# A change to a kernel

A Trainium2 kernel in raw Bass. Each change is traced through the code before it is run; then its result is given, and at the end why.

## The inputs

From the reference program:

~~~python
D_MODEL = 1024
BATCH = 1
SEQ = 256
DEPTH = 2
HEAD_DIM = 64
CONV_CH = 512
CONV_K = 3
FOX_HEADS = 8
FOX_WIDTH = FOX_HEADS * HEAD_DIM
EVEN_IN = 3 * CONV_CH + 3 * FOX_WIDTH + FOX_HEADS
Q_BLOCK = 128
NSA_GROUPS = 4
NSA_HPG = 4
NSA_HEADS = NSA_GROUPS * NSA_HPG
NSA_WIDTH = NSA_HEADS * HEAD_DIM
NSA_KV = NSA_GROUPS * HEAD_DIM
CMP_LEN = 32
CMP_STRIDE = 16
SLC_LEN = 64
SLC_TOPN = 16
WINDOW = 512
SLC_QCHUNK = 16
ODD_IN = NSA_WIDTH + 6 * NSA_KV + 3 * NSA_HEADS
REL_BUCKETS = 32
REL_MAX_DIST = 128
PEER_HEADS = 8
PEER_NKEYS = 128
PEER_EXPERTS = PEER_NKEYS * PEER_NKEYS
PEER_QDIM = 128
PEER_TOPK = 16
PEER_CHUNK = 128
N_EVEN = (DEPTH + 1) // 2
N_ODD = DEPTH // 2
EPS = 1e-6
NEG_INF = -1e30
FORCE_SCORE = 1e6
N_HEADS = D_MODEL // HEAD_DIM
SWA_Q_HEADS = N_HEADS // 2
SWA_KV_HEADS = max(1, SWA_Q_HEADS // 4)
MOBA_HEADS = N_HEADS - SWA_Q_HEADS
SWA_WIDTH = SWA_Q_HEADS * HEAD_DIM
SWA_KV_WIDTH = SWA_KV_HEADS * HEAD_DIM
MOBA_WIDTH = MOBA_HEADS * HEAD_DIM
def setup_inputs(seed=0):
    out = dict(first_inputs(seed))
    for name, value in second_inputs(seed + 1).items():
        if name != "x":
            out[name + "_2"] = value
    return out
def setup_inputs(seed=0):
    import zlib
    import numpy as np
    out = dict(_drawn_inputs(seed))
    spreads = {}
    factors = {'ada_b': 3.166,
     'even_q_g': 8.0,
     'even_k_g': 8.0,
     'odd_b_gate': 48.79,
     'odd_q_g': 8.0,
     'odd_k_g': 8.0,
     'odd_cmp_pos': 4.393,
     'ada_b_2': 2.764,
     'mix_b_in_2': 5.7,
     'attn_sinks_2': 4.736,
     'group_gain_2': 8.207,
     'rel_table': 4.234}
    for name, (base, spread) in spreads.items():
        noise = np.random.default_rng([zlib.crc32(name.encode()), seed]).standard_normal(out[name].shape)
        drawn = base * np.exp(spread * noise) if base else spread * noise
        out[name] = jnp.asarray(drawn.astype(out[name].dtype))
    for name, factor in factors.items():
        out[name] = (out[name] * factor).astype(out[name].dtype)
    return out
~~~

## The kernel

This version passes the check below. Parts that the changes do not touch are left out, as marked.

~~~python
import math
from contextlib import ExitStack
import numpy as np
import concourse.bass as bass
from concourse import mybir
F32 = mybir.dt.float32
F32R = mybir.dt.float32r
U32 = mybir.dt.uint32
ALU = mybir.AluOpType
ACT = mybir.ActivationFunctionType
AX = mybir.AxisListType
P = 128
S = 256
TT = S // P
# ... lines 15 to 18 left out
EPS = 1e-6
BIG = 1e30
FMAX = 3.0e38
UNIT = 1024
SLOTS = 4
FF = 2816
NF = FF // P
NE = 128
PH = 8
TOPK = 16
NCMP = 15
CMP_LEN = 32
# ... lines 31 to 37 stand in the diff
EARLY = 6 * KD
NVEC = 30
TW = 384
_COLS = [("ident", P), ("ones", P), ("bd", P), ("iota", P), ("cmask", TW), ("rowmask", 1),
         ("adab", NVEC * KD), ("norm", 4 * KD), ("pre", 6 * KD), ("post", 6 * KD),
         ("convw", 12), ("bf", 1), ("fqg", 1), ("fkg", 1), ("nqg", 1), ("nkg", 3),
         ("pos", 2 * CMP_LEN), ("w2", 2 * P), ("keys", 2 * NE), ("bgate", 48),
         ("mixb", 2 * 13), ("gain", 2 * KD), ("sinks", 2 * 8)]
COL = {}
_at = 0
for _n, _w in _COLS:
    COL[_n] = (_at, _w)
    _at += _w
NPAR = _at
TAB = {"rel": (0, 16), "rel2": (16, 16), "hot": (32, 512), "mask": (544, 512), "mask2": (1056, 512)}
# ... lines 53 to 64 left out
def program(nc, xT, par, tab, vrow, cond, ada, stream, outT, upto=None):
# ... lines 66 to 79 left out
    split_no = {ph: i for i, ph in enumerate(p for p in PHASES if p[:3] in ("pee", "ffn"))}
# ... lines 81 to 85 left out
    with ExitStack() as ctx:
# ... lines 87 to 90 left out
        def over(name, other, shape, at=0, dt=F32R):
            return nc.alloc_sbuf_tensor_at(name, shape, dt, offset=place[other] + 4 * at)
# ... lines 93 to 97 left out
        ps = [ctx.enter_context(nc.psum_tensor(f"ps{i}", [P, 512], F32)) for i in range(8)]
# ... lines 99 to 105 left out
        small = sb("small", [P, 64])
        arena = sb("arena", [P, NE, S])
        score = sb("score", [P, TT, 16, NE])
        whi = sb("unit_high", [P, 2, UNIT], F32R)
        pick = sb("pick", [P, 7, NE])
        flat = arena[:].rearrange("p a b -> p (a b)")
# ... lines 112 to 120 left out
        ident, ones, bd, iota = pc("ident"), pc("ones"), pc("bd"), pc("iota")
        eps = small[:, 0:1]
# ... lines 123 to 129 left out
        v_sb = cut(4 * TT * 2 * P).rearrange("p (a b) -> p a b", b=P)
# ... lines 131 to 143 left out
        gates = cut(TT * 48).rearrange("p (a b) -> p a b", a=TT)
        gsum = cut(TT * 48).rearrange("p (a b) -> p a b", a=TT)
# ... lines 146 to 168 left out
        adaw = score[:].rearrange("p a g n -> p (a g n)").rearrange("p (a n) -> p a n", a=SLOTS)
# ... lines 170 to 172 left out
        hparts = over("hidden_parts", "arena", [P, 2, NF, S], sum_at)
        cut(2 * NF * S)
        assert used[0] <= ffn_at
        vsum = small[:, 40:64].rearrange("p (v k) -> p v k", k=KD)
        r_sv = pick[:, 0:2, :].rearrange("p a b -> p (a b)").rearrange("p (g k) -> p g k", g=16)
        r_si = sb("r_si", [P, 16, TOPK], U32)
        r_sif = pick[:, 2:4, :].rearrange("p a b -> p (a b)").rearrange("p (g k) -> p g k", g=16)
        r_cv = pick[:, 4, :].rearrange("p (g k) -> p g k", g=PH)
        r_ci = sb("r_ci", [P, PH, TOPK], U32)
        r_ab = sb("r_ab", [P, 2, NE], U32)
        r_abf = pick[:, 5:7, :]
        r_out = sb("r_out", [P, TT, 3, NE])
        r_outT = sb("r_outT", [P, 3, S])
        r_sum = small[:, 8:16]
        r_rec = small[:, 16:24]
# ... lines 188 to 195 stand in the diff
        xhi = over("expert_x_high", "x", [P, KD, S])
        xlo = over("expert_x_low", "hT", [P, KD, S])
        wlo = over("unit_low", "ring", [P, SLOTS, UNIT])
        xparts = over("norm_parts", "score", [P, 2, KD, S])
        ahi = over("expert_high", "pick", [P, 2, S])
        alo = over("expert_low", "r_out", [P, 2, S])
        ysb = flat[:, NE * S - TT * D:].rearrange("p (t n) -> p t n", t=TT)
        pq = stat
        passed = sem("passed")
        params_in = sem("params_in")
        loaded = [sem(f"unit_loaded{s}") for s in range(SLOTS)]
# ... lines 207 to 266 left out
        gelu_ready = sem("gelu_ready")
# ... lines 268 to 270 left out
        routeT_ready = sem("routeT_ready")
        routeT_read = sem("routeT_read")
        column_ready = sem("column_ready")
        gates_split = sem("gates_split")
        ones_ready = sem("ones_ready")
        unit_mult = sem("unit_mult")
        x_saved = sem("x_saved")
        x_back = sem("x_back")
        hot_ready = sem("hot_ready")
        hot2_ready = sem("hot2_ready")
        g_ready = sem("g_ready")
        g_read = sem("g_read")
# ... lines 283 to 296 left out
        def wait_unit(pe, unit, it=0, per=0):
# ... lines 298 to 300 left out
        def wait_used(eng, unit, it=0, per=0):
# ... lines 302 to 307 left out
        def _(sp):
            sp.dma_start(cond_early, cond[0:1, 0:D].to_broadcast([P, D])).then_inc(c_in, 16)
# ... lines 310 to 320 left out
            with sp.Fori(1, rounds) as i:
# ... lines 322 to 331 left out
        def _(pe):
            def products(out, unit, rhs, it=0, per=0, m=P, h_from=None):
                w = slot_of(unit)
                wait_unit(pe, unit, it, per)
                for kt in range(KD):
                    if h_from is not None:
                        pe.wait_ge(h_ready, h_from + kt + 1)
                    mm = pe.matmul(out, w[:, kt, 0:m], rhs(kt), start=(kt == 0), stop=(kt == KD - 1))
                mm.then_inc(unit_done, 1)
            def products_split(out, unit, n, xh, xl, it=0, per=0, x_from=None):
                hi, lo = (w.rearrange("p (k n) -> p k n", k=KD) for w in parts_of(unit, n))
                pe.wait_ge(wlo_ready, it * per + (n + 1))
                for kt in range(KD):
# ... lines 345 to 348 left out
                    mm = pe.matmul(out, lo[:, kt, :], xh[:, kt, :], start=False, stop=(kt == KD - 1))
                mm.then_inc(unit_done, 1)
            def products_t(bank, unit, n=P, it=0, per=0, brow=None):
                w = slot_of(unit)
                wait_unit(pe, unit, it, per)
                for tt in range(TT):
                    out = bank[:, tt * n:(tt + 1) * n]
                    for kt in range(KD):
                        mm = pe.matmul(out, hT[:, kt, tt * P:(tt + 1) * P], w[:, kt, 0:n],
                                       start=(kt == 0), stop=(kt == KD - 1 and brow is None))
                    if brow is not None:
                        mm = pe.matmul(out, ones[0:1, :], brow, start=False, stop=True)
                mm.then_inc(unit_done, 1)
            def sum_squares(no):
                for kt in range(KD):
                    pe.wait_ge(sq_ready, 4 * no + kt // 2 + 1)
                    mm = pe.matmul(ps[0][:, 0:S], ones, sq[:, kt, :], start=(kt == 0), stop=(kt == KD - 1))
                mm.then_inc(ss_ready, 1)
# ... lines 367 to 370 left out
            def scores(g, k, inst):
                pe.wait_ge(neg_ready, g + k + 1)
                h = slice(inst["half"] * HD, inst["half"] * HD + HD)
                bank = ps[4 + k % 2]
                if inst["kind"] == "cmp":
                    for tt in range(TT):
                        mm = pe.matmul(bank[:, tt * NCMP:(tt + 1) * NCMP], inst["q"][h, tt * P:(tt + 1) * P],
                                       inst["k"][h, :], start=True, stop=True)
                else:
                    row = inst.get("row")
                    for tt in range(TT):
                        out = bank[:, 0:P] if tt == 0 else bank[:, P:TW]
                        n = P * (tt + 1)
                        mm = pe.matmul(out, inst["q"][h, tt * P:(tt + 1) * P], inst["k"][h, 0:n],
                                       start=True, stop=row is None)
                        if row is not None:
                            mm = pe.matmul(out, ones[0:1, :], row(n), start=False, stop=True)
                mm.then_inc(s_ready, 1)
            def turn(g, k, inst):
                bank, pr = ps[6 + k % 2], prob[:, k % 2]
                pe.wait_ge(pn_ready, g + k + 1)
                if inst["kind"] == "cmp":
                    for tt in range(TT):
                        mm = pe.transpose(bank[0:NCMP, tt * P:(tt + 1) * P], pr[:, tt * NCMP:(tt + 1) * NCMP], ident)
                else:
                    for b in range(3):
                        mm = pe.transpose(bank[:, b * P:(b + 1) * P], pr[:, b * P:(b + 1) * P], ident)
                mm.then_inc(t_ready, 1)
            def attend(g, k, inst, before=()):
# ... lines 400 to 406 left out
                if inst["kind"] == "cmp":
                    mm = pe.matmul(out, inst["v"], pT[0:NCMP, 0:S], start=begins, stop=ends)
                else:
                    pe.matmul(out, inst["v"][0], pT[:, 0:S], start=begins, stop=False)
                    mm = pe.matmul(out[:, P:S], inst["v"][1], pT[:, S:TW], start=False, stop=ends)
                if inst["last"]:
                    mm.then_inc(o_done, 1)
# ... lines 414 to 421 left out
            def spread(unit, n, it, per, f, first, last):
                hi, lo = (w.rearrange("p (k n) -> p k n", k=KD) for w in parts_of(unit, n))
                pe.wait_ge(wlo_ready, it * per + (n + 1))
                for m in range(KD):
# ... lines 426 to 428 left out
                    mm = pe.matmul(out, lo[:, m, :], hparts[:, 0, f, :], start=False, stop=last, skip_group_check=True)
                mm.then_inc(unit_done, 1)
            def spread_t(unit, n, a, it, per, first, last):
                hi, lo = parts_of(unit, n)
                pe.wait_ge(wlo_ready, it * per + (n + 1))
                for tt in range(TT):
                    toks = slice(tt * P, (tt + 1) * P)
                    for c, (act_part, w) in enumerate(((ahi, hi), (ahi, lo), (alo, hi))):
                        for b in range(2):
                            mm = pe.matmul(ps[4 + 2 * tt + b][:, :], act_part[:, a % 2, toks], w[:, b * 512:(b + 1) * 512],
                                           start=first and c == 0, stop=last and c == 2)
                mm.then_inc(unit_done, 1)
# ... lines 441 to 490 left out
            def mix1(u):
# ... lines 492 to 515 left out
                for a in range(2):
                    pe.wait_ge(blk_ready, 2 * (a + 1))
                    for q in range(4):
                        w = slot_of(u + 4 * a + q)
                        wait_unit(pe, u + 4 * a + q)
                        for l in range(8):
                            mm = pe.matmul(ps[a][:, 0:2 * NCMP], w[:, l, :], blk[:, a, q * 8 + l, :, :],
                                           start=(q == 0 and l == 0), stop=(q == 3 and l == 7))
                        mm.then_inc(unit_done, 1)
# ... lines 525 to 531 left out
                for c in range(2):
                    mm = pe.matmul(ps[1][0:NCMP, c * P:(c + 1) * P], chid[:, 1, c * NCMP:(c + 1) * NCMP],
                                   pc("w2", P, P), start=True, stop=True)
                mm.then_inc(cmp_mm, 1)
# ... lines 536 to 539 left out
                with pe.Fori(0, 2) as i:
# ... lines 541 to 548 left out
                with pe.Fori(0, 4) as i:
# ... lines 550 to 572 left out
            def hyb(ph, l, u):
# ... lines 574 to 602 left out
                with pe.Fori(0, 3) as i:
# ... lines 604 to 608 left out
                for grp in range(2):
                    for kt in range(4):
                        mm = pe.matmul(ps[grp][:, 0:S], ones, sq[:, 4 * grp + kt, :], start=(kt == 0), stop=(kt == 3))
                mm.then_inc(on_ready, 1)
                pe.wait_ge(on_ready, 6 * l + 6)
                output(u)
            def ffn(ph, no, u):
                n = split0[ph]
                with pe.Fori(0, NF // 2) as i:
# ... lines 618 to 626 left out
                with pe.Fori(0, 4) as i:
# ... lines 628 to 633 left out
            def peer(ph, l, u):
# ... lines 635 to 639 left out
                for hd in range(PH):
# ... lines 641 to 645 left out
                    for tt in range(TT):
                        for half in range(2):
                            rows_ = slice(half * HD, half * HD + HD)
                            mm = pe.matmul(ps[2 + 2 * (hd % 2) + half][:, tt * P:(tt + 1) * P],
                                           pq[rows_, hd % 2, tt * P:(tt + 1) * P], keys[rows_, :],
                                           start=True, stop=True)
                    mm.then_inc(ps_ready, 1)
                u += PH
                n = split0[ph] - NPLAIN
                with pe.Fori(0, NPLAIN // 4) as i:
                    for e in range(4):
                        pe.wait_ge(gelu_ready, i * 4 + (NE * l + e + 1))
                        products(ps[e % 2][:, 0:S], u + e, h, i, 4)
                def expert(k, it=0, per=0, x_from=None):
# ... lines 660 to 666 stand in the diff
                        out = ps[4 + g % GB][:, t * NE:(t + 1) * NE]
                        pe.matmul(out, hot[:, g % 2, 2, t, :], hot[:, g % 2, 0, t, :], start=True, stop=False)
                        mm = pe.matmul(out, hot[:, g % 2, 2, t, :], hot[:, g % 2, 1, t, :], start=False, stop=True)
                    mm.then_inc(g_ready, 1)
                for k in range(NPLAIN, NPLAIN + 4):
                    expert(k, 0, 0, 4 * split_no[ph] if k == NPLAIN else None)
                with pe.Fori(0, (DIRECT - NPLAIN) // 4 - 1) as i:
# ... lines 674 to 693 stand in the diff
                pe.wait_ge(alo_ready, a + 2)
                for k in range(4):
                    spread_t(u + k, n + k, a + k, 0, 0, k == 0, False)
                with pe.Fori(0, NE // 4 - 2) as i:
                    for k in range(4, 8):
                        spread_t(u + k, n + k, a + k, i, 4, False, False)
                for k in range(NE - 4, NE):
                    spread_t(u + k, n + k, a + k, 0, 0, False, k == NE - 1)
                for b in range(2):
                    pe.wait_ge(y_act, 2 * l + b + 1)
                    pe.wait_ge(y_dve, 2 * l + b + 1)
                    for k in range(4 * b, 4 * b + 4):
                        for tt in range(TT):
                            c0 = (k % 2) * S + tt * P
                            mm = pe.transpose(ps[k // 2][:, c0:c0 + P], ysb[:, tt, k * P:(k + 1) * P], ident)
                        if k % 2:
                            mm.then_inc(y_turned, 1)
            pe.wait_ge(params_in, 48)
            for ph in phases:
                sum_squares(norm_no[ph])
                if ph == "mix0":
                    pe.wait_ge(tab_ready, 1)
                    for a, name in enumerate(("rel", "rel2")):
                        c0, w = TAB[name]
                        h0 = TAB["hot"][0]
                        mm = pe.matmul(ps[2 + a][0:16, :], tabs[0:32, c0:c0 + w], tabs[0:32, h0:h0 + 512],
                                       start=True, stop=True)
                    mm.then_inc(tab_read, 1)
# ... lines 722 to 735 left out
        def _(act):
# ... lines 737 to 742 left out
            def have(func):
                act.drain()
                nc.scalar.activation(small[:, 30:31], eps, func)
            def norm_in(no, ph):
# ... lines 747 to 759 left out
                elif ph.startswith("peer"):
                    have(ACT.Gelu_apprx_tanh)
# ... lines 762 to 784 left out
            def exps(g, k, inst):
# ... lines 786 to 788 left out
                for tt in range(TT):
                    cols = slice(tt * NCMP, (tt + 1) * NCMP) if n else (slice(0, P) if tt == 0 else slice(P, TW))
# ... lines 791 to 803 left out
            def attention(g, insts):
                exps(g, 0, insts[0])
                exps(g, 1, insts[1])
                for k, inst in enumerate(insts):
# ... lines 808 to 849 left out
            def mix1(u):
# ... lines 851 to 862 left out
                for a in range(2):
                    wait_used(act, u + 4 * a + 3)
                    nc.scalar.activation(chid[:, a, 0:2 * NCMP], ps[a][:, 0:2 * NCMP], ACT.Gelu_apprx_tanh).then_inc(cmp_h, 1)
# ... lines 866 to 873 left out
                with act.Fori(0, 2) as i:
# ... lines 875 to 880 left out
                with act.Fori(0, 4) as i:
                    attention(i * 12 + att0["mix1"], insts)
            def hyb(ph, l, u):
# ... lines 884 to 896 left out
                with act.Fori(0, 3) as i:
# ... lines 898 to 907 left out
            def ffn(ph, no, u):
                n = split0[ph]
                with act.Fori(0, NF // 2) as i:
# ... lines 911 to 920 left out
                with act.Fori(0, 5) as i:
# ... lines 922 to 924 left out
            def peer(ph, l, u):
                for hd in range(PH):
# ... lines 927 to 931 left out
                    for half in range(2):
                        c = nc.scalar.copy(score[:, :, 2 * hd + half, :],
                                           ps[2 + 2 * (hd % 2) + half][:, 0:S].rearrange("p (t n) -> p t n", t=TT))
                    c.then_inc(ps_read, 1)
                u += PH
                n = split0[ph] - NPLAIN
                act.wait_ge(x_saved, 16 * (l + 1))
                for q in range(4):
                    nc.scalar.copy(xhi[:, 2 * q:2 * q + 2, :], hT[:, 2 * q:2 * q + 2, :]).then_inc(xhi_ready, 1)
                def gelu(j):
                    wait_used(act, u + j)
                    if j >= NPLAIN - 2:
                        high(u + j + 2, n + j + 2)
                    nc.scalar.activation(arena[:, j, :], ps[j % 2][:, 0:S], ACT.Gelu_apprx_tanh).then_inc(gelu_ready, 1)
                def gelu_aside(j, it=0, per=0):
                    wait_used(act, u + j, it, per)
                    high(u + j + 2, n + j + 2, it, per)
                    act.wait_ge(unit_mult, it * per + (S // 4 * l + j - DIRECT + 1))
                    nc.scalar.activation(gel[:, j % 2, :], ps[j % 2][:, 0:S], ACT.Gelu_apprx_tanh).then_inc(gelu_ready, 1)
                oT4 = r_outT[:].rearrange("p w (c b t) -> p w c b t", b=GB, t=4)
                def rows_hot(g, it=0, per=0):
                    act.wait_ge(g_ready, it * per + (S // 4 * l + g + 1))
                    for t in range(4):
                        nc.scalar.activation(hot[:, g % 2, 2, t, :], iota, ACT.Square, bias=oT4[:, 0, it + g // 4, g % 4, t:t + 1])
                    act.drain()
                    nc.scalar.activation(hot[:, g % 2, 2, :, :], hot_sq[:, g % 2, 2, :, :], ACT.Relu, bias=1.0,
                                         scale=-1.0).then_inc(hot2_ready, 1)
                for j in range(DIRECT):
                    gelu(j)
                    if j in EXP_AFTER:
                        tt = EXP_AFTER.index(j)
                        act.wait_ge(rexp_in, TT * l + tt + 1)
                        nc.scalar.activation(r_out[:, tt, 2, :], r_cv[:].rearrange("p g k -> p (g k)"), ACT.Exp).then_inc(rexp_out, 1)
# ... lines 965 to 979 stand in the diff
                    nc.scalar.copy(ahi[:, slot, :], arena[:, j, :]).then_inc(ahi_ready, 1)
                act.wait_ge(g_read, S // 4 * (l + 1) + GB)
                act.wait_ge(unit_mult, S // 4 * (l + 1) + 2)
                for k in range(2):
                    activations_high(k, k)
                for e in range(4):
                    wait_used(act, u + e)
                    activations_high(e + 2, e % 2)
                    high(u + e + 2, n + e + 2)
                act.wait_ge(c_late_in, 16 * (l + 1))
                nc.scalar.activation(cond_late, cond_late, ACT.Silu).then_inc(c_ready, 1)
                with act.Fori(1, NE // 4 - 1) as i:
# ... lines 992 to 1025 left out
        def _(dve):
            V = nc.vector
            def low(unit, n, it=0, per=0):
                hi, lo = parts_of(unit, n)
                dve.wait_ge(whi_ready, it * per + (n + 1))
                V.tensor_tensor(out=lo, in0=ring[:, unit % SLOTS, :], in1=hi, op=ALU.subtract).then_inc(wlo_ready, 1)
            def norm_low(ph, xl, xh):
                for q in range(4):
                    dve.wait_ge(xhi_ready, 4 * split_no[ph] + q + 1)
                    V.tensor_tensor(out=xl[:, 2 * q:2 * q + 2, :], in0=hT[:, 2 * q:2 * q + 2, :],
                                    in1=xh[:, 2 * q:2 * q + 2, :], op=ALU.subtract).then_inc(xlo_ready, 1)
            def norm_in(ph, vec, gain):
                V.scalar_tensor_tensor(out=acol[:], in0=mods[:, vec + 1, :], scalar=1.0, in1=gain, op0=ALU.add, op1=ALU.mult)
                if ph.startswith("ffn"):
                    for k in range(2):
                        low(start[ph] + k, split0[ph] + k)
# ... lines 1042 to 1044 left out
                for kt in range(KD):
                    V.scalar_tensor_tensor(out=hT[:, kt, :], in0=x[:, kt, :], scalar=acol[:, kt:kt + 1], in1=stat[:, 1],
                                           op0=ALU.mult, op1=ALU.mult).then_inc(mid_ready, 1)
            def y_of(n, bank=4):
                return ps[bank + n // 2][:, (n % 2) * S:(n % 2 + 1) * S]
            def add_plain(ph, vec):
# ... lines 1051 to 1055 left out
                for n in range(KD):
                    if turned:
                        dve.wait_ge(y_turned, 4 * int(ph[-1]) + n // 2 + 1)
                    V.scalar_tensor_tensor(out=x[:, n, :], in0=y_of(n, 0 if turned else 4), scalar=mods[:, vec + 2, n:n + 1], in1=x[:, n, :],
                                           op0=ALU.mult, op1=ALU.add).then_inc(x_ready, 1)
                dve.drain()
            def add_normed(ph, vec, post, factor):
                V.scalar_tensor_tensor(out=acol[:], in0=mods[:, vec + 2, :], scalar=factor, in1=post, op0=ALU.mult, op1=ALU.mult)
# ... lines 1064 to 1066 left out
                for n in range(KD):
                    V.scalar_tensor_tensor(out=gtmp[:, n, :], in0=y_of(n), scalar=acol[:, n:n + 1], in1=stat[:, 1],
                                           op0=ALU.mult, op1=ALU.mult)
# ... lines 1070 to 1074 left out
            def head_norm(c, out, bank, gcol, n=S, b=0):
# ... lines 1076 to 1079 left out
                V.scalar_tensor_tensor(out=out, in0=bank[:, 0:n], scalar=gcol, in1=hrec[:, 0:n],
                                       op0=ALU.mult, op1=ALU.mult).then_inc(hn_out, 1)
            def lowest(g, k, inst):
# ... lines 1083 to 1086 left out
                for tt in range(TT):
                    if inst["kind"] == "cmp":
                        cols = slice(tt * NCMP, (tt + 1) * NCMP)
                        o = (1 - tt) * P + CMP_LEN - 1
                        bias = nb[:, inst["nb"], inst["half"], o:o + 16 * (NCMP - 1) + 1:16]
                    else:
                        cols = slice(0, P) if tt == 0 else slice(P, TW)
# ... lines 1094 to 1100 left out
            def normalize(g, k, inst):
# ... lines 1102 to 1108 left out
                for tt in range(TT):
                    if inst["kind"] == "cmp":
                        cols = slice(tt * NCMP, (tt + 1) * NCMP)
                    else:
                        cols = slice(0, P) if tt == 0 else slice(P, TW)
                    gate = inst["gate"][:, tt:tt + 1] if "gate" in inst else None
                    m = V.tensor_scalar(prob[:, b, cols], prob[:, b, cols], rinv[:, b, tt:tt + 1], gate, ALU.mult,
                                        ALU.bypass if gate is None else ALU.mult)
# ... lines 1117 to 1121 left out
            def ada_unit(c, k, n, cond_row, it=0, per=0):
# ... lines 1123 to 1129 left out
                V.tensor_tensor_reduce(out=w, in0=w, in1=cond_row, scale=1.0, scalar=0.0, op0=ALU.mult, op1=ALU.add,
# ... lines 1131 to 1135 left out
            def mix0(u):
# ... lines 1137 to 1140 left out
                V.scalar_tensor_tensor(out=ftmp[0:8, 1, :], in0=ftmp[0:8, 0, :], scalar=-1.0, in1=ftmp[0:8, 0, :],
                                       op0=ALU.mult, op1=ALU.min).then_inc(logf_ready, 1)
                gq = small[:, 1:2]
                V.tensor_scalar(gq, pc("fqg"), -SCALE, None, ALU.mult)
# ... lines 1145 to 1163 left out
                V.scalar_tensor_tensor(out=ftmp[0:8, 1, :], in0=ftmp[0:8, 0, :], scalar=0.0, in1=ftmp[0:8, 3, :],
                                       op0=ALU.min, op1=ALU.subtract)
                V.memset(ftmp[0:8, 2, :], 1.0)
                dve.drain()
                V.tensor_tensor_scan(cum[0:8, :], ftmp[0:8, 2, :], ftmp[0:8, 1, :], 0.0, ALU.mult, ALU.add).then_inc(cum_ready, 1)
# ... lines 1169 to 1171 left out
                def conv_mid(r):
                    dve.wait_ge(conv_c, r + 1)
                    wait_used(dve, u + 3 * r + 1)
                    V.tensor_tensor(out=u_pad[:, 2:S + 2], in0=ps[(3 * r + 1) % 2][:, 0:S], in1=ccs, op=ALU.mult).then_inc(conv_u, 1)
                    dve.drain()
                    wc = [prm[:, w0 + 3 * r + q:w0 + 3 * r + q + 1] for q in range(3)]
                    V.tensor_scalar(conv_t[:, 0, :], u_pad[:, 0:S], wc[0], None, ALU.mult)
                    dve.drain()
                    V.scalar_tensor_tensor(out=conv_t[:, 1, :], in0=u_pad[:, 1:S + 1], scalar=wc[1], in1=conv_t[:, 0, :],
                                           op0=ALU.mult, op1=ALU.add)
                    dve.drain()
                    V.scalar_tensor_tensor(out=conv_t[:, 0, :], in0=u_pad[:, 2:S + 2], scalar=wc[2], in1=conv_t[:, 1, :],
                                           op0=ALU.mult, op1=ALU.add)
                def conv_end(r):
                    dve.drain()
                    wait_used(dve, u + 3 * r + 2)
                    V.tensor_tensor(out=oT[:, r, :], in0=ps[(3 * r + 2) % 2][:, 0:S], in1=conv_t[:, 0, :],
                                    op=ALU.mult).then_inc(conv_out, 1)
# ... lines 1190 to 1206 left out
            def mix1(u):
                hn = hn0["mix1"]
                gq = small[:, 2:3]
                V.tensor_scalar(gq, pc("nqg"), -SCALE, None, ALU.mult)
# ... lines 1211 to 1216 left out
                V.tensor_tensor(out=gsum, in0=ps[2][:, 0:TT * 48].rearrange("p (a b) -> p a b", a=TT),
                                in1=pc("bgate").unsqueeze(1).to_broadcast([P, TT, 48]), op=ALU.add).then_inc(gate_z, 1)
                dve.wait_ge(gate_s, 1)
                g3 = gates[:].rearrange("p t (h y) -> p t h y", y=3)
                V.tensor_scalar(g3[:, 0, :, 0], g3[:, 0, :, 0], pc("rowmask"), None, ALU.mult).then_inc(gate_ready, 1)
# ... lines 1222 to 1224 left out
                with dve.Fori(0, 2) as i:
                    for e in range(4):
                        head_norm(i * 4 + (hn + 5 + e), qs_all[:, i * 4 + e, :], ps[e % 2], gq, b=e % 2)
                with dve.Fori(0, 4) as i:
                    g, r = i * 12 + att0["mix1"], i * 2 + pair0["mix1"]
                    insts = [dict(half=f, kind="cmp" if kind == 0 else "full", nb=half, gate=g6[:, :, half, f, i, kind])
# ... lines 1231 to 1234 left out
                    for k, inst in enumerate(insts):
# ... lines 1236 to 1244 left out
            def hyb(ph, l, u):
                bcol = prm[:, COL["mixb"][0] + 13 * l:COL["mixb"][0] + 13 * l + 13]
                def project(out, bank, col, scale):
                    V.tensor_scalar(out, bank[:, 0:S], col, scale, ALU.add, ALU.mult).then_inc(q_ready, 1)
# ... lines 1249 to 1259 left out
                def pairs(i, more):
                    g, r = i * 4 + att0[ph], i * 2 + pair0[ph]
                    V.tensor_scalar(nsk, sk[:, i, :], -1.0, None, ALU.mult)
# ... lines 1263 to 1283 left out
                with dve.Fori(0, 3) as i:
# ... lines 1285 to 1288 left out
                for grp in range(2):
                    V.reciprocal(sq[:, grp, :], conv_t[:, grp, :])
                    dve.drain()
                    for kt in range(4):
                        n = 4 * grp + kt
                        m = V.scalar_tensor_tensor(out=oT[:, n, :], in0=oT[:, n, :], scalar=prm[:, g0 + n:g0 + n + 1],
                                                   in1=sq[:, grp, :], op0=ALU.mult, op1=ALU.mult)
                    m.then_inc(on_ready, 1)
                dve.drain()
            def ffn(ph, no, u):
                norm_low(ph, xparts[:, 1], xparts[:, 0])
                n = split0[ph]
                with dve.Fori(0, NF // 2) as i:
                    for e in range(2):
                        g, k = u + 2 * e, n + 2 * e
                        low(g + 2, k + 2, i, 4)
                        dve.wait_ge(silu_ready, i * 2 + (NF * no + e + 1))
                        wait_used(dve, g + 1, i, 4)
                        V.tensor_tensor(out=hid[:, e, :], in0=ps[2 * e + 1][:, 0:S], in1=sl[:, e, :],
                                        op=ALU.mult).then_inc(ffn_h, 1)
                        low(g + 3, k + 3, i, 4)
                        dve.wait_ge(hhi_ready, i * 2 + (NF * no + e + 1))
                        f = i * 2 + e
                        V.tensor_tensor(out=hparts[:, 1, f, :], in0=hid[:, e, :], in1=hparts[:, 0, f, :],
                                        op=ALU.subtract).then_inc(hlo_ready, 1)
                u, n = u + 2 * NF, n + 2 * NF
                with dve.Fori(0, 5) as i:
                    for e in range(4):
                        low(u + e + 2, n + e + 2, i, 4)
            def peer(ph, l, u):
                u += PH
                n = split0[ph] - NPLAIN
                steps, lows = [0], [NPLAIN]
                def step():
# ... lines 1323 to 1326 left out
                    if steps[0] >= PLAIN_STEPS:
                        low(u + lows[0], n + lows[0])
                        lows[0] += 1
# ... lines 1330 to 1334 left out
                def gates(tt):
                    dve.wait_ge(rexp_out, TT * l + tt + 1)
                    e3 = r_out[:, tt, 2, :].rearrange("p (h k) -> p h k", h=PH)
# ... lines 1338 to 1341 left out
                    V.tensor_tensor(out=e3, in0=e3, in1=r_rec.unsqueeze(2).to_broadcast([P, PH, TOPK]),
                                    op=ALU.mult).then_inc(route_ready, 1)
                dve.wait_ge(ps_read, PH * (l + 1))
                for tt in range(TT):
                    sc = score[:, tt]
# ... lines 1347 to 1366 left out
                    for h in groups(PH, 4):
                        V.tensor_tensor(out=cand[:, h], in0=sv4[:, h, 0, :].unsqueeze(2).to_broadcast([P, TOPK, TOPK]),
                                        in1=sv4[:, h, 1, :].unsqueeze(1).to_broadcast([P, TOPK, TOPK]), op=ALU.add)
# ... lines 1370 to 1392 left out
                    V.tensor_tensor(out=r_cv, in0=r_cv, in1=r_sum.unsqueeze(2).to_broadcast([P, PH, TOPK]),
                                    op=ALU.subtract).then_inc(rexp_in, 1)
                    dve.drain()
                    assert EXP_AFTER[tt] + 1 <= lows[0] <= EXP_AFTER[tt] + 3, (tt, lows[0])
                    si4 = r_sif.rearrange("p (h w) k -> p h w k", w=2)
                    for w in range(2):
                        for c in range(0, PH, 2):
                            k0 = c * TOPK
                            V.tensor_tensor(out=eq, in0=r_abf[:, w, k0:k0 + 2 * TOPK].unsqueeze(2).to_broadcast([P, 2 * TOPK, TOPK]),
                                            in1=iota[:, 0:TOPK].unsqueeze(1).to_broadcast([P, 2 * TOPK, TOPK]), op=ALU.is_equal)
                            dve.drain()
                            for h in range(2):
                                part = eq[:, h * TOPK:(h + 1) * TOPK, :]
                                V.tensor_tensor(out=part, in0=part,
                                                in1=si4[:, c + h, w, :].unsqueeze(1).to_broadcast([P, TOPK, TOPK]), op=ALU.mult)
                            dve.drain()
                            V.tensor_reduce(r_out[:, tt, w, k0:k0 + 2 * TOPK], eq, AX.X, ALU.add)
# ... lines 1410 to 1416 stand in the diff
                    V.tensor_tensor(out=arena[:, it * per + j, :], in0=gel[:, j % 2, :], in1=arena[:, it * per + j, :],
                                    op=ALU.mult).then_inc(unit_mult, 1)
                def weigh(g, it=0, per=0):
                    dve.wait_ge(g_ready, it * per + (S // 4 * l + g + 3))
# ... lines 1421 to 1465 stand in the diff
                def activations_low(j, k, it=0, per=0):
                    dve.wait_ge(ahi_ready, it * per + (k + 1))
                    V.tensor_tensor(out=alo[:, k % 2, :], in0=arena[:, j, :], in1=ahi[:, k % 2, :],
                                    op=ALU.subtract).then_inc(alo_ready, 1)
                def turn(it, cc, more=True, late=False):
                    m = EARLY + 96 * l
                    q = -1
                    for e in range(32):
                        k = e + 2
                        if more or k < 32:
                            activations_low(it * 32 + k, a + k, it, 32)
                            low(u + k, n + k, it, 32)
# ... lines 1478 to 1488 left out
                    turn(1, 0)
                    turn(2, 1)
                else:
                    with dve.Fori(1, 3) as i:
                        turn(i, 1)
                turn(3, 1, False)
                wait_used(dve, u + NE - 1)
                for b in range(2):
                    V.tensor_copy(ysb[:, 1, b * 512:(b + 1) * 512], ps[6 + b][:]).then_inc(y_dve, 1)
            V.memset(eps, EPS)
            V.memset(small[:, 4:5], 0.0).then_inc(neg_ready, 2)
# ... lines 1500 to 1506 stand in the diff
            dve.sem_inc(g_ready, 2)
            V.memset(small[:, 24:25], 0.0).then_inc(setup_done, 1)
            dve.wait_ge(c_ready, 1)
            for k in range(KD):
                ada_unit(0, k, k, cond_early)
            dve.wait_ge(params_in, 48)
            ada_take(0, 0)
            h0 = TAB["hot"][0]
            V.tensor_scalar(tabs[0:32, h0:h0 + 512], tabs[0:32, h0:h0 + 512], -1.0, None, ALU.mult).then_inc(tab_ready, 1)
            for k in range(KD):
                ada_unit(1, k, KD + k, cond_early)
                if k == 3:
                    dve.wait_ge(tab_read, 1)
                    for a, name in enumerate(("mask", "mask2")):
# ... lines 1521 to 1548 left out
        def _(pool):
            G = nc.gpsimd
# ... lines 1551 to 1561 left out
            def mix1():
                for a in range(2):
                    pool.wait_ge(kv_raw, 2 * a + 2)
                    for c in range(2):
                        src = kcv[:, 2 * a + c, :]
                        toks = bass.AP(src.tensor, src.offset, [list(src.ap[0]), [1, CMP_LEN], [16, NCMP]])
                        G.tensor_tensor(out=blk[:, a, :, c, :], in0=toks,
                                        in1=pc("pos", a * CMP_LEN, CMP_LEN).unsqueeze(2).to_broadcast([P, CMP_LEN, NCMP]),
# ... lines 1570 to 1572 left out
                for i in range(4):
                    for half in range(2):
# ... lines 1575 to 1577 left out
                        G.tensor_copy(qs[:, half, :], qs_all[:, i * 2 + half, :]).then_inc(q_staged, 1)
# ... lines 1579 to 1581 left out
                    pool.dma_start(vr[0:1, :, :, :], vrow).then_inc(vr_in, 16)
                for i in range(4):
                    for e in range(2):
                        pool.wait_ge(o_read, i * 2 + (e + pair0[ph] - 1))
                        for f in range(2):
                            bias(e, f, i + (16 + 4 * f) if e == 0 else i * 2 + (24 + f))
            def peer(ph, l):
                pool.wait_ge(x_ready, KD * phases.index(ph))
                pool.dma_start(x_home, x[:]).then_inc(x_saved, 16)
                G.memset(arena[:, DIRECT:NE, :], 1.0).then_inc(ones_ready, 1)
                if l == 0:
                    for c in range(8):
# ... lines 1594 to 1607 stand in the diff
                pool.dma_start(cond_late, cond.to_broadcast([P, 2 * D])).then_inc(c_late_in, 16)
                pool.dma_start(x[:], x_home).then_inc(x_back, 16)
                pool.wait_ge(g_read, S // 4 * (l + 1) + GB)
                m = EARLY + 96 * l
                for q in range(SLOTS):
                    pool.dma_start(adaw[:, q], ada[m + q]).then_inc(ada_late[q], 16)
                with pool.Fori(0, 96 // SLOTS - 1) as i:
                    for q in range(SLOTS):
                        pool.wait_ge(ada_used, i * SLOTS + (m + q + 1))
                        pool.dma_start(adaw[:, q], ada[i * SLOTS + (m + SLOTS + q)]).then_inc(ada_late[q], 16)
            def bias_out():
                pool.wait_ge(tab_ready, 2)
# ... lines 1620 to 1633 left out
norm_no_h = {ph: i for i, ph in enumerate(PHASES)}
# ... lines 1635 to 1693 left out
def bias_constants():
    dist = 255 - np.arange(512)
    hot = ((buckets(dist)[None] == np.arange(32)[:, None]) & (dist >= 0)[None]).astype(np.float32)
# ... lines 1697 to 1700 left out
    return hot, mask, mask2
def packed_params(a):
# ... lines 1703 to 1718 left out
    parts = {
        "ident": np.eye(P, dtype=f), "ones": np.ones((P, P), f), "bd": block_diagonal(np.ones((HD, HD), f)),
        "iota": np.broadcast_to(t.astype(f), (P, P)), "cmask": cmask,
# ... lines 1722 to 1734 left out
def packed_tables(a):
    hot, mask, mask2 = bias_constants()
    out = np.zeros((32, NTAB), np.float32)
    for name, v in (("rel", a["rel_table"]), ("rel2", a["rel_bias_2"]), ("hot", hot), ("mask", mask), ("mask2", mask2)):
# ... lines 1739 to 1766 left out
~~~

## The check

Each version is built for the chip and then run in the instruction-level simulator with its race detector on. The run must end, and the outputs must be finite and agree with the reference within bounds. A version can fail by a data race, a semaphore race, a deadlock, NaN or inf, wrong values, a read of memory that it has not written, or a refusal by the build. The simulator fills memory that was never written with NaN and refuses most reads of bytes that still belong to an earlier tile.

## Change 1, to the kernel above

~~~diff
--- before.py
+++ after.py
@@ -31,7 +31,8 @@
 GB = 4
 NPLAIN = 16
 DIRECT = 64
-BEFORE = 4
+BEFORE = 8
+SINGLE = 48
 PLAIN_STEPS = 38
 EXP_AFTER = (15, 51)
 FIRST = 2 * KD
@@ -188,8 +189,9 @@
         eq = r_outT[:].rearrange("p w t -> p (w t)")[:, 0:2 * TOPK * TOPK].rearrange("p (n c) -> p n c", c=TOPK)
         hot = over("one_hots", "score", [P, 2, 3, 4, NE])
         hot_sq = hot[:].bitcast(F32)
-        hot_j = over("column_hots", "score", [P, 4, NE], at=2 * 3 * 4 * NE, dt=F32)
-        gel = over("unit_gelu", "score", [P, 2, S], at=(2 * 3 + 1) * 4 * NE, dt=F32)
+        hot_j = over("column_hots", "score", [P, 2, 4, NE], at=2 * 3 * 4 * NE, dt=F32)
+        gel = ps[3][:].rearrange("p (a b) -> p a b", a=2)
+        route_j, route_g = ps[2][:, 0:S], ps[2][:, S:2 * S]
         gate_hi = over("gate_high", "r_si", [P, S])
         gate_h = gate_hi[:].bitcast(F32)
         gate_lo = over("gate_low", "r_ab", [P, S], dt=F32)
@@ -660,7 +662,7 @@
                     pe.wait_ge(gelu_ready, it * per + (NE * l + k + 1))
                     products_split(ps[k % 2][:, 0:S], u + k, n + k, xhi, xlo, it, per, x_from)
                 def gate(g, it=0, per=0):
-                    pe.wait_ge(hot_ready, it * per + (S // 4 * l + g + 2))
+                    pe.wait_ge(hot_ready, it * per + (S // 4 * l + g + 3))
                     pe.wait_ge(hot2_ready, it * per + (S // 4 * l + g + 1))
                     pe.wait_ge(g_read, it * per + (S // 4 * l + g + 1))
                     for t in range(4):
@@ -674,20 +676,21 @@
                     for e in range(4):
                         expert(NPLAIN + 4 + e, i, 4)
                 for k in range(DIRECT, DIRECT + BEFORE):
-                    if k == DIRECT + BEFORE - 1:
+                    if k == DIRECT + 4:
                         for tt in range(TT):
                             pe.wait_ge(route_ready, TT * l + tt + 1)
-                            for w in range(3):
-                                mm = pe.transpose(ps[2][:, w * P:(w + 1) * P] if tt == 0 else ps[3][:, w * P:(w + 1) * P],
-                                                  r_out[:, tt, w, :], ident)
-                            mm.then_inc(routeT_ready, 1)
+                            for w, out in enumerate((ps[4][:, 0:S], route_j, route_g)):
+                                mm = pe.transpose(out[:, tt * P:(tt + 1) * P], r_out[:, tt, w, :], ident)
+                        mm.then_inc(routeT_ready, 1)
                     expert(k)
-                with pe.Fori(0, (NE - DIRECT - BEFORE) // 4) as i:
+                with pe.Fori(0, SINGLE // 4) as i:
                     for e in range(4):
                         expert(DIRECT + BEFORE + e, i, 4)
                         gate(e, i, 4)
-                for g in range(NE - DIRECT - BEFORE, S // 4):
-                    gate(g)
+                for e in range(NE - DIRECT - BEFORE - SINGLE):
+                    expert(DIRECT + BEFORE + SINGLE + e)
+                    gate(SINGLE + 2 * e)
+                    gate(SINGLE + 2 * e + 1)
                 u += NE
                 n += NE
                 a = NE * l
@@ -965,15 +968,19 @@
                         have(ACT.Gelu_apprx_tanh)
                 for j in range(DIRECT, DIRECT + BEFORE):
                     gelu_aside(j)
-                act.wait_ge(routeT_read, TT * (l + 1))
-                for g in range(2):
-                    rows_hot(g)
-                with act.Fori(0, (NE - DIRECT - BEFORE) // 4) as i:
+                    if j == DIRECT + 4:
+                        act.wait_ge(routeT_read, l + 1)
+                        rows_hot(0)
+                    if j == DIRECT + 5:
+                        rows_hot(1)
+                with act.Fori(0, SINGLE // 4) as i:
                     for e in range(4):
                         gelu_aside(DIRECT + BEFORE + e, i, 4)
                         rows_hot(e + 2, i, 4)
-                for g in range(S // 4 - 2, S // 4):
-                    rows_hot(g)
+                for e in range(NE - DIRECT - BEFORE - SINGLE):
+                    gelu_aside(DIRECT + BEFORE + SINGLE + e)
+                    for g in range(SINGLE + 2 * e + 2, min(SINGLE + 2 * e + 4, S // 4)):
+                        rows_hot(g)
                 u += NE
                 n += NE
                 def activations_high(j, slot):
@@ -1410,7 +1417,7 @@
                             dve.drain()
                             step()
                 gates(1)
-                while lows[0] < DIRECT + BEFORE:
+                while lows[0] < DIRECT + 2:
                     step()
                 def unit_times(j, it=0, per=0):
                     dve.wait_ge(gelu_ready, it * per + (NE * l + j + 3))
@@ -1421,45 +1428,44 @@
                     a = arena[:].rearrange("p j (c b t) -> p j c b t", b=GB, t=4)[:, :, it + g // GB, g % GB, :]
                     V.tensor_tensor(out=a, in0=ps[4 + g % GB][:].rearrange("p (t j) -> p j t", t=4), in1=a,
                                     op=ALU.mult).then_inc(g_read, 1)
-                dve.wait_ge(ones_ready, l + 1)
-                unit_times(DIRECT)
-                low(u + DIRECT + 4, n + DIRECT + 4)
-                for tt in range(TT):
-                    dve.wait_ge(routeT_ready, TT * l + tt + 1)
-                    toks = slice(tt * P, (tt + 1) * P)
-                    V.tensor_copy(r_outT[:, 1:3, toks], ps[2 + tt][:, P:3 * P].rearrange("p (w t) -> p w t", w=2))
-                    V.tensor_scalar(r_outT[:, 0, toks], ps[2 + tt][:, 0:P], -1.0, None, ALU.mult)
-                    dve.drain()
-                    V.tensor_copy(small[:, 61:62], r_outT[:, 0, tt * P:tt * P + 1]).then_inc(routeT_read, 1)
-                V.tensor_copy(gate_hi[:], r_outT[:, 2, :])
-                dve.drain()
-                V.tensor_tensor(out=gate_lo[:], in0=r_outT[:, 2, :], in1=gate_h, op=ALU.subtract).then_inc(gates_split, 1)
-                oT4 = r_outT[:].rearrange("p w (c b t) -> p w c b t", b=GB, t=4)
                 def columns_hot(g, it=0, per=0):
                     dve.wait_ge(hot_ready, it * per + (S // 4 * l + g + 1))
-                    V.tensor_tensor(out=hot_j[:], in0=iota.unsqueeze(1).to_broadcast([P, 4, NE]),
-                                    in1=oT4[:, 1, it + g // GB, g % GB, :].unsqueeze(2).to_broadcast([P, 4, NE]),
-                                    op=ALU.is_equal).then_inc(column_ready, 1)
-                for g in range(2):
-                    columns_hot(g)
-                unit_times(DIRECT + 1)
-                low(u + DIRECT + 5, n + DIRECT + 5)
-                for j in range(2, BEFORE):
-                    unit_times(DIRECT + j)
+                    V.tensor_tensor(out=hot_j[:, g % 2], in0=iota.unsqueeze(1).to_broadcast([P, 4, NE]),
+                                    in1=route_j.rearrange("p (c b t) -> p c b t", b=GB, t=4)[:, it + g // GB, g % GB, :]
+                                    .unsqueeze(2).to_broadcast([P, 4, NE]), op=ALU.is_equal).then_inc(column_ready, 1)
+                dve.wait_ge(ones_ready, l + 1)
+                for j in range(DIRECT, DIRECT + BEFORE):
+                    low(u + j + 2, n + j + 2)
+                    unit_times(j)
+                    if j == DIRECT + 2:
+                        dve.wait_ge(routeT_ready, l + 1)
+                        V.tensor_scalar(r_outT[:, 0, :], ps[4][:, 0:S], -1.0, None, ALU.mult)
+                        V.tensor_copy(gate_hi[:], route_g)
+                        dve.drain()
+                        V.tensor_copy(small[:, 61:62], r_outT[:, 0, 0:1]).then_inc(routeT_read, 1)
+                    if j == DIRECT + 3:
+                        V.tensor_tensor(out=gate_lo[:], in0=route_g, in1=gate_h, op=ALU.subtract).then_inc(gates_split, 1)
+                        for g in range(2):
+                            columns_hot(g)
                 dve.drain()
-                with dve.Fori(0, (NE - DIRECT - BEFORE) // 4) as i:
+                with dve.Fori(0, SINGLE // 4) as i:
                     for e in range(4):
                         weigh(e, i, 4)
                         low(u + DIRECT + BEFORE + e + 2, n + DIRECT + BEFORE + e + 2, i, 4)
+                        columns_hot(e + 2, i, 4)
                         dve.drain()
                         unit_times(DIRECT + BEFORE + e, i, 4)
-                        columns_hot(e + 2, i, 4)
                         dve.drain()
-                for g in range(NE - DIRECT - BEFORE, S // 4):
-                    if g + 2 < S // 4:
-                        columns_hot(g + 2)
-                    weigh(g)
-                dve.drain()
+                for e in range(NE - DIRECT - BEFORE - SINGLE):
+                    for g in range(SINGLE + 2 * e, SINGLE + 2 * e + 2):
+                        weigh(g)
+                        if g + 2 < S // 4:
+                            columns_hot(g + 2)
+                        if g % 2 == 0:
+                            low(u + DIRECT + BEFORE + SINGLE + e + 2, n + DIRECT + BEFORE + SINGLE + e + 2)
+                    dve.drain()
+                    unit_times(DIRECT + BEFORE + SINGLE + e)
+                    dve.drain()
                 u += NE
                 n += NE
                 a = NE * l
@@ -1500,7 +1506,7 @@
             V.memset(small[:, 5:6], 0.0).then_inc(ffn_h, 2)
             V.memset(small[:, 6:7], 0.0).then_inc(gelu_ready, 2)
             V.memset(small[:, 7:8], 0.0).then_inc(g_read, GB)
-            V.memset(small[:, 3:4], 0.0).then_inc(hot_ready, 1)
+            V.memset(small[:, 3:4], 0.0).then_inc(hot_ready, 2)
             dve.sem_inc(unit_mult, 2)
             for semaphore in (hn_std, o_read):
                 dve.sem_inc(semaphore, 1)
@@ -1594,14 +1600,13 @@
                         rows4 = bias_rows[4 * c:4 * c + 4]
                         src = bass.AP(rows4.tensor, rows4.offset + P - 1, [[512, 4], [-1, P], [1, TW]])
                         pool.dma_start(bias_tiles[4 * c:4 * c + 4], src).then_inc(bias_shifted, 16)
-                pool.wait_ge(routeT_read, TT * (l + 1))
                 pool.wait_ge(gates_split, l + 1)
                 parts = [gate_hi[:].bitcast(F32), gate_lo[:]]
                 for g in range(S // 4):
                     pool.wait_ge(g_ready, S // 4 * l + g + 1)
                     pool.wait_ge(column_ready, S // 4 * l + g + 1)
                     for w in range(2):
-                        m = G.tensor_tensor(out=hot[:, g % 2, w, :, :], in0=hot_j[:],
+                        m = G.tensor_tensor(out=hot[:, g % 2, w, :, :], in0=hot_j[:, g % 2],
                                             in1=parts[w][:, 4 * g:4 * g + 4].unsqueeze(2).to_broadcast([P, 4, NE]), op=ALU.mult)
                     m.then_inc(hot_ready, 1)
                 pool.wait_ge(unit_done, start[ph] + PH + NE)
~~~

### Trace

1. The diff, in order.
 - `BEFORE` goes 4→8; `SINGLE = 48` is new.
 - `hot_j` gets two slots in `score`; `gel` moves from `score` to `ps[3]` (two halves of 256 columns); `route_j` and `route_g` name the halves of `ps[2]`.
 - PE: `gate` waits `hot_ready` one higher; the route transposes go to `ps[4]` and `ps[2]` at k=68 with one `routeT_ready` increment; the tail runs one expert and two gates per trip.
 - ACT: `rows_hot(0)` and `rows_hot(1)` move inside the BEFORE loop; new tail.
 - DVE: lows stop at 65; the BEFORE loop, main loop and tail are re-ordered; `hot_ready` gets seed 2.
 - Pool: the `routeT_read` wait is dropped; it reads `hot_j[:, g % 2]`.

2. Space. `hot` takes 2·3·4·128 = 3072 floats of `score`, and `hot_j` takes 2·4·128 = 1024 at offset 3072. They end at 4096, which is TT·16·NE = 4096. This fits exactly, and `gel` no longer needs room there.

3. Operand legality. `unit_times` has `gel` (PSUM) and `arena` (SBUF); `columns_hot` has `iota` and `route_j`; `gate_lo` has `route_g` and `gate_h`. Each VectorE instruction has one PSUM tensor input and fp32 data. Pool reads only `hot_j`, `gate_hi` and `gate_lo`, all SBUF, so GpSimd does not touch PSUM.

4. Lows. The `while` ends with 64 and 65 done. The BEFORE loop does `low(j+2)` for j=64..71, giving 66..73. Main gives 74..121. The tail does `BEFORE + SINGLE + e + 2`, giving 122..129. The next stage starts at unit NE+2 = 130. No gap or repeat. ACT's `high(j+2)` inside `gelu_aside(j)` covers the same numbers.

5. Do the route waits hang? PE at k=68 waits `route_ready` for both tt; both come from `gates`, before this DVE loop. Expert 67 needs low 67, made at DVE j=65. DVE waits `routeT_ready` at j=66, after `low(68)` and `unit_times(66)`. ACT waits `routeT_read >= l+1` after `gelu_aside(68)`, whose `unit_mult >= 64l+5` needs, with seed 2, three multiplies (64, 65, 66). DVE's j=66 body has done these. The chain moves.

6. Gate loop, first trip, l=0. `columns_hot(0)` and `(1)` need `hot_ready` 1 and 2, met by the seed. Pool g=0 needs `g_ready >= 1` (seed 2) and `column_ready >= 1`, and raises `hot_ready` to 3. `gate(0)` waits for 3, for `hot2_ready >= 1` and for `g_read >= 1` (seed 4). `weigh(0)` waits `g_ready >= 3`. `columns_hot(2)` waits for 3, so Pool has finished reading slot 0. No cycle.

7. Middle and last trips. At g=30, `columns_hot(30)` waits for 31 = 2+29, so Pool has finished g=0..28 and slot 0 is free. In the tail, e=0 runs expert 120 and gates 48 and 49; ACT then runs `rows_hot` 50 and 51, and DVE makes columns 50 and 51. `low(122)` needs `high(122)` from `gelu_aside(120)`, whose Gelu, behind that `high`, needs `unit_mult` 57, so 55 multiplies, already past. At e=7 expert 127 and gates 62 and 63 run, and the `min` and `g + 2 < S // 4` bounds stop further rows and columns. Multiplies total 8+48+8 = 64 per layer, as `S // 4 * l` expects.

8. Does dropping the Pool wait leave the gate parts unordered? `gates_split` is incremented by the subtract that writes `gate_lo`; before it a `dve.drain()` follows the copy into `gate_hi`. Pool waits for `gates_split`, so both parts are complete. `hot_j` is covered by `column_ready`.

9. Bank 4 as a route buffer. DVE reads `ps[4][:, 0:S]`, drains, then raises `routeT_read`. `gate(0)` writes `ps[4]` only after `hot2_ready`, from `rows_hot(0)`, behind that wait. Closed. `ps[2]` is written by PE before `routeT_ready` and then read by DVE alone through the gate loops.

10. The arena. `weigh` covers all units of four tokens and `unit_times` covers one unit over all tokens, so they cross at one block. Drains stand between them in the main loop and tail, and one stands before the main loop. The two `weigh` calls of a tail trip take different tokens. Closed.

11. Bank 3: can ACT write one half while DVE reads the other? `gel` is `ps[3][:].rearrange("p (a b) -> p a b", a=2)`, so both halves are one 2 KiB bank on all 128 partitions. The write is `nc.scalar.activation(gel[:, j % 2, :], ...)`; the read is `in0=gel[:, j % 2, :]` in `unit_times`. The PSUM page of the Trainium skill states that ScalarE and VectorE on the same bank × quadrant at once collide, even at disjoint columns.

12. The waits are tested on j=64, 65. `unit_times(64)` needs `gelu_ready >= 67`: the seed 2 plus gelus 0..64. `gelu_aside(65)` waits `unit_mult >= 65 - 64 + 1 = 2`, which the seed already satisfies. It needs expert 65, whose low 65 was made in the `while` loop, and its `high(67)` follows expert 65. Nothing there waits for `unit_times(64)`. So ACT may write half 1 while DVE reads half 0.

13. Could the main loop close it? For j=72, `unit_times(72)` follows `weigh(0)`, `low(74)` and `columns_hot(2)`. `gelu_aside(73)` waits `unit_mult >= 10`, meaning eight multiplies, units 64..71; unit 72 is not included. Expert 73 needs low 73, from the BEFORE loop. `rows_hot(2)` between the gelus waits for `gate(0)` only. The pair is again unordered. In the tail, `gelu_aside(121)` needs 56 multiplies, through unit 119, and `unit_times(120)` stays free. The two-deep `unit_mult` protects each half's bytes but not the bank.

14. Is an alternating pair elsewhere kept in one bank? Experts use `ps[k % 2]`, gates `ps[4 + g % GB]`, scores `ps[4 + k % 2]`, and the final copies `ps[6 + b]`; each slot is a whole bank. The old `gel` in SBUF had no bank rule. The shared `ps[3]` is new exposure.

15. Weighing. Counts, slots, operands, lows and the tail close. What stays open is the ACT write against the DVE read of bank 3, unordered at every unit from 64 to 127. Values would be right byte for byte, so the expected first failure is a PSUM bank conflict under the race detector, as early as units 64 and 65. The residual doubt is whether the check compares banks or only bytes.

Verdict before the run: it fails with a data race (chance of passing: 32 in 100).

### Result

The version failed with a data race.

~~~text
PsumBankConflict: PSUM bank conflict (core 0): Activation WRITE(ps3) and the earlier DVE READ(ps3) both use PSUM bank 3, partitions 0-31, and nothing orders them: the earlier instruction is DVE instruction #641 and engine Activation is only synchronized with DVE instructions through #639.
Prior Instruction I-10546 : DVE TensorTensor wait:S[gelu_ready]>=67 out=[dt.float32@arena_set+16384:[[32768, 128], [1, 256]]] in=[dt.float32@ps3_set:[[512, 128], [1, 256]], dt.float32@arena_set+16384:[[32768, 128], [1, 256]]] op=AluOpType.mult  update:S[unit_mult]++1
Current Instruction I-7311 : ACT Activation wait:S[unit_mult]>=2 out=[dt.float32@ps3_set+256:[[512, 128], [1, 256]]] in=[dt.float32@ps1_set:[[512, 128], [1, 256]], 0, 1, 0] func=ActivationFunctionType.Gelu_apprx_tanh  update:S[gelu_ready]++1
~~~

## Trying a fix

Steps 11 and 12 found this fault: DVE instruction #641, the `unit_times(64)` multiply, reads `ps3`, while the Activation WRITE to `ps3_set+256` waits only for `unit_mult` >= 2, the seed, so it is ordered through #639. `gel` must leave the single bank; SBUF floats of `pick` are idle here.

~~~diff
--- before.py
+++ after.py
@@ -191,5 +191,5 @@
         hot_sq = hot[:].bitcast(F32)
         hot_j = over("column_hots", "score", [P, 2, 4, NE], at=2 * 3 * 4 * NE, dt=F32)
-        gel = ps[3][:].rearrange("p (a b) -> p a b", a=2)
+        gel = over("unit_gelu", "pick", [P, 2, S], dt=F32)
         route_j, route_g = ps[2][:, 0:S], ps[2][:, S:2 * S]
         gate_hi = over("gate_high", "r_si", [P, S])
~~~

SBUF has no bank rule, and `unit_mult` already guards each slot's bytes. The 512 floats cover `r_sv` and `r_sif`; `pick` has 896. Their last printed reads precede `gates(1)`; by the assert and eight steps, low 64 likely follows them, and ACT reaches gelu 64 only through expert 64. `ahi` reuses these bytes after the final `unit_mult` wait. The remaining risks are an unprinted user of `pick`, or another fault hidden in the re-ordered loops; both look small. Chance of passing: 84 in 100.

The patched version passed the check.

The run confirms that the bank conflict is gone and that no second fault shows in the simulator; the patched version was not run on a chip. The patch cures the fault by taking the shared bank away, adds no wait and keeps the overlap. It gives up only the move of `gel` into PSUM. "waits only for" holds for the wait on the instruction that the message prints, but "so it is ordered through #639" does not follow from it: the seed gives no order after the early `dve.sem_inc(unit_mult, 2)`. `gelu_aside(65)` also runs `wait_used` and `high`, and the order through #639 likely comes by expert 65, which waits for low 65. The order of low 64 rests on left-out lines of `step`, marked likely.

## Why change 1 failed

The PSUM page of the Trainium skill gives the deciding rule: ScalarE and VectorE may not be in one bank and quadrant at once, disjoint columns included. Before the change `gel` lay in `score`, in SBUF, so the two-deep `unit_mult` wait was enough.

By that page a run on a chip would go wrong if the accesses overlap: colliding reads mostly return wrong data and the run ends with an error. No chip was run.

The trace in hindsight. The cause was reached. Steps 11 and 12 decided it: one bank, and a wait that the seed already meets. Recounts agree: lows 66 to 73, 74 to 121 and 122 to 129; `unit_mult` 10 for unit 73, so eight multiplies; 58 for unit 121, so 56.

Step 15 is false for a chip in "Values would be right byte for byte": the PSUM page that step 11 cites has colliding reads return mostly wrong data and colliding writes mostly dropped, although writes that collide only with a read landed intact.

Its open doubt is settled: the check compares banks, not only bytes. The later unordered pairs of step 13 follow from the same kind of wait but are not named by the message, so they are likely only. The patched version removes them too, since `gel` no longer lies in a bank, and its pass shows no second fault.

To carry over. When a two-slot buffer written by ScalarE and read by VectorE moves from SBUF into PSUM, check that the slots lie in different banks or different quadrants, or that waits order each write after the read of the other slot, because a wait that is two deep protects only each slot's own bytes.
